# A change to a kernel

A Trainium2 kernel in raw Bass for eight cores. Each change is traced through the code before it is run; then its result is given, and at the end why.

## The inputs

From the reference program:

~~~python
D_MODEL = 1024
BATCH = 1
SEQ = 512
DEPTH = 1
HEAD_DIM = 64
MIX_WIDTH = D_MODEL
FOX_WIDTH = MIX_WIDTH // 2
NSA_WIDTH = MIX_WIDTH - FOX_WIDTH
FOX_HEADS = FOX_WIDTH // HEAD_DIM
NSA_HEADS = NSA_WIDTH // HEAD_DIM
NSA_KV_HEADS = 2
NSA_GROUP = NSA_HEADS // NSA_KV_HEADS
NSA_KV_WIDTH = NSA_KV_HEADS * HEAD_DIM
Q_BLOCK = 128
CMP_BLOCK = 32
CMP_STRIDE = 16
CMP_HIDDEN = 2 * HEAD_DIM
SLC_BLOCK = 64
N_SELECT = 16
WINDOW = 512
ROPE_THETA = 10000.0
RMS_EPS = 1e-6
SLC_RATIO = SLC_BLOCK // CMP_STRIDE
CMP_PAD_LEFT = CMP_BLOCK // CMP_STRIDE - 1
N_OVERLAP = (SLC_BLOCK + CMP_BLOCK) // CMP_STRIDE - 1
IN_SPLITS = (FOX_WIDTH, FOX_WIDTH, FOX_WIDTH, FOX_HEADS, FOX_WIDTH,
             NSA_WIDTH, NSA_KV_WIDTH, NSA_KV_WIDTH, NSA_KV_WIDTH, NSA_KV_WIDTH,
             NSA_KV_WIDTH, NSA_KV_WIDTH, 3 * NSA_HEADS, NSA_WIDTH)
IN_WIDTH = 4 * FOX_WIDTH + FOX_HEADS + 2 * NSA_WIDTH + 6 * NSA_KV_WIDTH + 3 * NSA_HEADS
kernel_name = 'hybrid_fox_nsa_block'
def setup_inputs(seed: int = 0) -> dict:
    key = jax.random.key(seed)
    ks = jax.random.split(key, 16)
    f32 = jnp.float32
    def nrm(k, shape, fan_in):
        return jax.random.normal(k, shape, f32) * (fan_in ** -0.5)
    flat = CMP_BLOCK * HEAD_DIM
    return {
        'x': jax.random.normal(ks[0], (BATCH, SEQ, D_MODEL), f32),
        'c': jax.random.normal(ks[1], (BATCH, D_MODEL), f32),
        'g_pre': 1.0 + 0.05 * jax.random.normal(ks[2], (DEPTH, D_MODEL), f32),
        'g_post': 1.0 + 0.05 * jax.random.normal(ks[3], (DEPTH, D_MODEL), f32),
        'w_ada': nrm(ks[4], (DEPTH, D_MODEL, 3 * D_MODEL), D_MODEL),
        'b_ada': 0.01 * jax.random.normal(ks[5], (DEPTH, 3 * D_MODEL), f32),
        'w_in': nrm(ks[6], (DEPTH, D_MODEL, IN_WIDTH), D_MODEL),
        'b_forget': jax.random.uniform(ks[7], (DEPTH, FOX_HEADS), f32, 3.0, 6.0),
        'w_cmp_k1': nrm(ks[8], (DEPTH, flat, CMP_HIDDEN), flat),
        'w_cmp_k2': nrm(ks[9], (DEPTH, CMP_HIDDEN, HEAD_DIM), CMP_HIDDEN),
        'w_cmp_v1': nrm(ks[10], (DEPTH, flat, CMP_HIDDEN), flat),
        'w_cmp_v2': nrm(ks[11], (DEPTH, CMP_HIDDEN, HEAD_DIM), CMP_HIDDEN),
        'pe_cmp_k': 0.1 * jax.random.normal(ks[12], (DEPTH, CMP_BLOCK, HEAD_DIM), f32),
        'pe_cmp_v': 0.1 * jax.random.normal(ks[13], (DEPTH, CMP_BLOCK, HEAD_DIM), f32),
        'w_out': nrm(ks[14], (DEPTH, MIX_WIDTH, D_MODEL), MIX_WIDTH),
    }
def setup_inputs(seed=0):
    import zlib
    import numpy as np
    out = dict(_drawn_inputs(seed))
    spreads = {}
    factors = {'b_ada': 4.216, 'pe_cmp_k': 8.0, 'pe_cmp_v': 3.267}
    for name, (base, spread) in spreads.items():
        noise = np.random.default_rng([zlib.crc32(name.encode()), seed]).standard_normal(out[name].shape)
        drawn = base * np.exp(spread * noise) if base else spread * noise
        out[name] = jnp.asarray(drawn.astype(out[name].dtype))
    for name, factor in factors.items():
        out[name] = (out[name] * factor).astype(out[name].dtype)
    return out
~~~

## The kernel

This version passes the check below. Parts that the changes do not touch are left out, as marked.

~~~python
from contextlib import ExitStack
import concourse.bass as bass
from concourse import mybir
F32 = mybir.dt.float32
R32 = mybir.dt.float32r
ALU = mybir.AluOpType
ACT = mybir.ActivationFunctionType
AX_X = mybir.AxisListType.X
NCORES = 8
P = 128
SEQ = 512
DM = 1024
HD = 64
OWN = SEQ // NCORES
NT = SEQ // P
KD = DM // P
FOX_W = DM // 2
FOX_H = FOX_W // HD
NSA_H = FOX_H
NPAIR = FOX_H // 2
KV_W = 2 * HD
CMP_BLOCK, CMP_STRIDE = 32, 16
NCMP = (SEQ - CMP_BLOCK) // CMP_STRIDE + 1
NC = NCMP + 1
KC = CMP_BLOCK * HD // P
XW = SEQ + OWN
EPS = 1e-6
NEG = -1.0e30
QSCALE = HD ** -0.5
C_FQ, C_FK, C_FV, C_FF = 0, FOX_W, 2 * FOX_W, 3 * FOX_W
C_FZ = C_FF + FOX_H
C_NQ = C_FZ + FOX_W
C_KC = C_NQ + FOX_W
C_VC, C_KS, C_VS, C_KW, C_VW = (C_KC + i * KV_W for i in range(1, 6))
C_NG = C_KC + 6 * KV_W
C_NZ = C_NG + 3 * NSA_H
V_C, V_GPRE, V_BSHIFT, V_BSCALE, V_PEK, V_PEV, V_END = 0, 8, 16, 24, 32, 64, 96
K_ID, K_PAIR, K_CMASK, K_END = 0, P, 2 * P, 2 * P + NC
T_KC, T_KS, T_KW, T_VC, T_FK0, T_FK1 = range(6)
W6 = 6 * P
VN_W = 2 * KV_W + FOX_H
W2ND = 2 * P + VN_W
UNITS = []
# ... lines 44 to 49 left out
UNIT = {u: n for n, u in enumerate(UNITS)}
WIDTH = dict(ada=1024, w6=W6, wq=1024, w2nd=W2ND, w1k=1024, w1v=1024, fv=FOX_W, gate=1024, wz=1024, wo=1024)
NRAW = 11
SPLIT = [u for u in UNITS if u[0] in ("w6", "w2nd", "fv")]
SPLITN = {u: n for n, u in enumerate(SPLIT)}
NSPLIT = 4
XPARTS = ((0, 2), (2, 4), (4, 6), (6, 7), (7, 8))
XPIECE = (0, 0, 1, 1, 2, 2, 3, 4)
INST = [(2 * j + g, b) for j in range(2) for b in range(2) for g in range(2)] + [(j, None) for j in range(NPAIR)]
NI = len(INST)
N_NSA = 2 * NPAIR
def landed(u):
    return 16 * (UNIT[u] // NRAW + 1)
def core_program(nc, d):
    with ExitStack() as ctx:
        def sb(name, shape, dt=F32, scope=None):
            return (scope or ctx).enter_context(nc.sbuf_tensor(name, shape, dt))
        def sem(name):
            return ctx.enter_context(nc.semaphore(name))
        bank = [ctx.enter_context(nc.psum_tensor(f"bank{i}", [P, 512], F32)) for i in range(8)]
        ADA_BANK, MISC_BANK, RSTD_BANK, AWAKE_BANK = bank[6], bank[7], bank[5], bank[4]
        OWN_SUM, OWN_RSTD = MISC_BANK[0:OWN, 2 * P:2 * P + 1], MISC_BANK[:, 2 * P + OWN:2 * P + 2 * OWN]
        Q_BANK, NG_BANK, Z_BANK = bank[6], bank[7], bank[2]
        S_BANK, PT_BANK, ON_BANK, C_BANK = bank[4:6], bank[6], bank[7], bank[3]
        OF_BANK, YT_BANK, G_BANK, OUT_BANK = (bank[0], bank[3]), bank[1], bank[7], (bank[2], bank[4])
        ZT_BANK = bank[0][:, 256:512]
# ... lines 76 to 113 left out
        pc = sb("pc", [P, NPAIR, NC])
        pcs = sb("pcs", [P, 3, NPAIR])
        pcT = sb("pcT", [P, P])
        negm = sb("negm", [P, 2])
        rowsum = sb("rowsum", [P, NI])
        rinv = sb("rinv", [P, NI])
        ssq = sb("ssq", [P, 3])
        rstd_o = sb("rstd_o", [P, 1])
        mhalf = sb("mhalf", [P, NT + 1])
        rows = sb("rows", [P, 2, 512])
        xres = sb("xres", [P, 512])
        yT = sb("yT", [P, NPAIR, P])
        sz = sb("sz", [P, 512])
        with ExitStack() as early:
            xT = sb("xT", [P, KD, SEQ], F32, early)
            rstd = sb("rstd", [P, SEQ], F32, early)
            own_sq = sb("own_sq", [P, OWN], F32, early)
            ada_sb = sb("ada_sb", [P, 2 * P], F32, early)
            ada_col = sb("ada_col", [P, 2], F32, early)
            var = sb("var", [P, NT + 1], F32, early)
            rstd_col = sb("rstd_col", [P, NT + 1], F32, early)
            ident32 = sb("ident32", [P, 32], F32, early)
            with ExitStack() as stats:
                sq_even = sb("sq_even", [P, 2, SEQ], F32, stats)
                sq_odd = sb("sq_odd", [P, 2, SEQ], F32, stats)
            x_own = sb("x_own", [P, KD, OWN], F32, early)
            h32 = sb("h32", [P, SEQ], F32, early)
        with ExitStack() as mid:
            t_swap = sb("t_swap", [P, 3, SEQ], F32, mid)
            k32 = sb("k32", [P, 3, SEQ], F32, mid)
            B = sb("B", [P, 2, KC, 2, NCMP], F32, mid)
            qa = sb("qa", [P, NPAIR, HD], F32, mid)
            qb = sb("qb", [P, NPAIR, HD], F32, mid)
        with ExitStack() as late:
            prob = sb("prob", [P, 2, SEQ], F32, late)
            pT = sb("pT", [P, 2, SEQ], F32, late)
            vf = sb("vf", [P, NT, FOX_W], F32, late)
            y = sb("y", [P, 2 * NPAIR, HD], F32, late)
            gg = sb("gg", [P, 512], F32, late)
            gacc = sb("gacc", [P, 1024], F32, late)
            o_sb = sb("o_sb", [P, 512], F32, late)
            fz = sb("ff_z", [FOX_H, SEQ], F32, late)
            fe = sb("ff_e", [FOX_H, SEQ], F32, late)
        ctx.enter_context(nc.sbuf_tensor("region", [P, 7680], F32))
        with ExitStack() as ffs:
            mask_raw = sb("mask_raw", [P, SEQ], F32, ffs)
            selm_raw = sb("selm_raw", [P, NPAIR + 1, P], F32, ffs)
        fc = sb("ff_c", [FOX_H, SEQ])
        cum_hi0 = sb("cum_hi0", [FOX_H, SEQ], R32)
        raw_landed = [sem(f"raw_landed{i}") for i in range(NRAW)]
        cols_in, kon_in, cs_in, small_in, mask_in, rows_in, xres_in, ng_in, xo_in = (sem(n) for n in (
            "cols_in", "kon_in", "cs_in", "small_in", "mask_in", "rows_in", "xres_in", "ng_in", "xo_in"))
        x_in = [sem(f"x_in{i}") for i in range(len(XPARTS))]
        fills_done, consts_done = sem("fills_done"), sem("consts_done")
        even_done, odd_done, sq_summed, ident_in, osq_own = (sem(n) for n in (
            "even_done", "odd_done", "sq_summed", "ident_in", "osq_own"))
        var_ready, var_done, root_done, rstd_ready, rstd_done = (sem(n) for n in (
            "var_ready", "var_done", "root_done", "rstd_ready", "rstd_done"))
        tanhc_done, silc_done = sem("tanhc_done"), sem("silc_done")
        ada_ready, ada_copied, col_ready, mod_done, xn_done = (sem(n) for n in (
            "ada_ready", "ada_copied", "col_ready", "mod_done", "xn_done"))
        h_hi_done, own_done, h32_done, h_cut = (sem(n) for n in ("h_hi_done", "own_done", "h32_done", "h_cut"))
        hi_done, split_done, split_used = sem("hi_done"), sem("split_done"), sem("split_used")
        acc_ready, acc_copied, fk_lo_done = sem("acc_ready"), sem("acc_copied"), sem("fk_lo_done")
        fk_ready, fk_hi_done = sem("fk_ready"), sem("fk_hi_done")
        swapped, cos_done = sem("swapped"), sem("cos_done")
        sin_done, k32_done, nk_hi_done, nk_done = (sem(n) for n in ("sin_done", "k32_done", "nk_hi_done", "nk_done"))
        q_used, ng_ready, ng_tanh, gates_done = (sem(n) for n in ("q_used", "ng_ready", "ng_tanh", "gates_done"))
        qfox_done, qnsa_done, qT_ready, q_hi_done, q_cut = (sem(n) for n in (
            "qfox_done", "qnsa_done", "qT_ready", "q_hi_done", "q_cut"))
        kw_sin_done, bv_done, bk_done = sem("kw_sin_done"), sem("bv_done"), sem("bk_done")
        hid_mid, hid_rows, hid_copied, hid_ready, hid_tanh, hid_done, hid4_done = (sem(n) for n in (
            "hid_mid", "hid_rows", "hid_copied", "hid_ready", "hid_tanh", "hid_done", "hid4_done"))
        kc2_ready, kcb_hi_done, kcb_done, vc2_ready, vcz_done = (sem(n) for n in (
            "kc2_ready", "kcb_hi_done", "kcb_done", "vc2_ready", "vcz_done"))
        vn_ready, vn_act, vn_dve, fv_ready, fv_act, fv_dve = (sem(n) for n in (
            "vn_ready", "vn_act", "vn_dve", "fv_ready", "fv_act", "fv_dve"))
        ffT_ready, ff_abs, ff_e, ff_ln, ff_cum, ff_hi, ff_hi0, ff_lo = (sem(n) for n in (
            "ffT_ready", "ff_abs", "ff_e", "ff_ln", "ff_cum", "ff_hi", "ff_hi0", "ff_lo"))
        sc_ready, c_masked, c_shift, c_exp, c_prob, pcT_ready, pcT_copied = (sem(n) for n in (
            "sc_ready", "c_masked", "c_shift", "c_exp", "c_prob", "pcT_ready", "pcT_copied"))
        s_ready, max_done, exp_done, pt_ready, pt_copied, pv_done = (sem(n) for n in (
            "s_ready", "max_done", "exp_done", "pt_ready", "pt_copied", "pv_done"))
        cmp_ready, y_mixed = sem("cmp_ready"), sem("y_mixed")
        gate_acc, g_ready, gg_done = sem("gate_acc"), sem("g_ready"), sem("gg_done")
        z_used, z_tanh, sz_done, zT_ready, yn_done = (sem(n) for n in ("z_used", "z_tanh", "sz_done", "zT_ready", "yn_done"))
        y_done, yT_ready, yT_done, o_ready = (sem(n) for n in ("y_done", "yT_ready", "yT_done", "o_ready"))
        osq_done, osum_ready, ovar_done, orstd_done, omul_done, o_done, stored = (sem(n) for n in (
            "osq_done", "osum_ready", "ovar_done", "orstd_done", "omul_done", "o_done", "stored"))
        dve_own = sem("dve_own")
        ident = kon[:, K_ID:K_ID + P]
        released = {}
        for _k in range(KD):
            released["ada", 2 * _k], released["ada", 2 * _k + 1] = (ada_ready, _k + 1), (ada_ready, _k + 1)
            released["wq", _k] = (q_used, _k + 1)
            released["gate", _k] = (gate_acc, _k + 1)
            released["wz", _k] = (z_used, _k + 1)
        for _w, kind in enumerate(("w1k", "w1v")):
            released[kind, 0] = (hid_mid, _w + 1)
            released[kind, 1] = (hid_rows, _w + 1)
        for u in SPLIT:
            released[u] = (split_done, SPLITN[u] + 1)
        def wait_split_slot(eng, n):
            if n >= NSPLIT:
                eng.wait_ge(split_used, n - NSPLIT + 1)
        def block_inputs(eng, which, done):
            pe0 = (V_PEK, V_PEV)[which]
            for g in range(2):
                rows_g = slice(HD * g, HD * g + HD)
                for par in range(2):
                    if which == 0:
                        src = bass.AP(tensor=k32, offset=HD * g * 3 * SEQ + T_KC * SEQ + par,
                                      ap=[[3 * SEQ, HD], [2, KC], [CMP_STRIDE, NCMP]])
                    else:
                        src = bass.AP(tensor=bank[T_VC], offset=HD * g * 512 + par,
                                      ap=[[512, HD], [2, KC], [CMP_STRIDE, NCMP]])
                    pe = vecT[rows_g, pe0 + KC * par:pe0 + KC * par + KC].unsqueeze(2).to_broadcast([HD, KC, NCMP])
# ... lines 231 to 235 left out
        def _(sp):
            for i, (k0, k1) in enumerate(XPARTS):
                sp.dma_start(xT[:, k0:k1, :], d["xT"][:, k0:k1, 0:SEQ]).then_inc(x_in[i], 16)
            for n, u in enumerate(UNITS):
                if n >= NRAW:
# ... lines 241 to 244 left out
                if u == ("w6", 5):
                    sp.wait_ge(var_done, NT)
                    sp.dma_start(x_own[:, :, :], d["xT"][:, :, SEQ:XW]).then_inc(xo_in, 16)
                if u == ("w6", 7):
                    sp.dma_start(kon[:, P:K_END], d["consts"][:, P:K_END]).then_inc(kon_in, 16)
# ... lines 250 to 259 left out
                    sp.dma_start(selm_raw[:, :, :], d["selm"]).then_inc(mask_in, 16)
                if u == ("gate", 7):
                    sp.dma_start(rows[:, :, :], d["rows"]).then_inc(rows_in, 16)
                    sp.dma_start(xres[:, :], d["x_own"]).then_inc(xres_in, 16)
            sp.wait_ge(o_done, 1)
            sp.dma_start(d["out"], o_sb[:, :]).then_inc(stored, 16)
            sp.wait_ge(stored, 16)
        @block.gpsimd
        def _(pool):
            pool.memset(ones[:, :], 1.0).then_inc(fills_done, 1)
            pool.memset(mhalf[:, :], -0.5).then_inc(fills_done, 1)
            pool.memset(q_bd[:, :, :], 0.0).then_inc(fills_done, 1)
            pool.memset(vcz[:, :, :], 0.0).then_inc(fills_done, 1)
            pool.memset(hid[:, :, :], 0.0).then_inc(fills_done, 1)
            pool.memset(hsum[:, :], 0.0).then_inc(fills_done, 1)
            pool.wait_ge(fills_done, 2)
            for m in (0, 2):
                pool.wait_ge(var_done, m + 2)
                pool.tensor_tensor(rstd_col[:, m:m + 2], var[:, m:m + 2], mhalf[:, m:m + 2], ALU.pow).then_inc(root_done, 1)
            def low(n):
                u = SPLIT[n]
                w = WIDTH[u[0]]
                pool.wait_ge(hi_done, n + 1)
                s = n % NSPLIT
                pool.tensor_tensor(w_lo[:, s, 0:w], raw[:, UNIT[u] % NRAW, 0:w], w_hi[:, s, 0:w].bitcast(F32),
                                   ALU.subtract).then_inc(split_done, 1)
            def sine(i):
                pool.wait_ge(cs_in, 32)
                pool.wait_ge(swapped, 4 * i + 4)
                pool.tensor_tensor(t_swap[:, i, :], t_swap[:, i, :], cs[:, 1, :], ALU.mult).then_inc(sin_done, 1)
            for n in range(7):
                low(n)
            pool.wait_ge(var_done, NT + 1)
            pool.tensor_tensor(rstd_col[0:OWN, NT:NT + 1], var[0:OWN, NT:NT + 1], mhalf[0:OWN, NT:NT + 1], ALU.pow)\
                .then_inc(root_done, 1)
            low(7)
            sine(T_KC)
            sine(T_KS)
            for n in range(KD, KD + 4):
                low(n)
            pool.wait_ge(k32_done, 1)
            pool.wait_ge(sin_done, 2)
            block_inputs(pool, 0, bk_done)
            for n in range(KD + 4, len(SPLIT)):
                low(n)
            pool.wait_ge(ovar_done, 1)
            pool.tensor_tensor(rstd_o[:, :], ssq[:, 2:3], mhalf[:, 0:1], ALU.pow).then_inc(orstd_done, 1)
        @block.scalar
        def _(act):
            act.dma_start(vecT[:, :], d["vec_cols"]).then_inc(cols_in, 16)
            act.dma_start(ident, d["consts"][:, 0:P]).then_inc(ident_in, 16)
            act.wait_ge(cols_in, 16)
            act.activation(silc[:, 1, :], vecT[:, V_C:V_C + KD], ACT.Tanh, scale=0.5).then_inc(tanhc_done, 1)
            for j in range(KD // 2):
                act.wait_ge(x_in[XPIECE[2 * j]], 16)
                if j >= 2:
                    act.wait_ge(sq_summed, 2 * j - 3)
                act.activation(sq_even[:, j % 2, :], xT[:, 2 * j, :], ACT.Square).then_inc(even_done, 1)
            def high(n):
                u = SPLIT[n]
                w = WIDTH[u[0]]
                act.wait_ge(raw_landed[UNIT[u] % NRAW], landed(u))
                wait_split_slot(act, n)
                act.activation(w_hi[:, n % NSPLIT, 0:w], raw[:, UNIT[u] % NRAW, 0:w], ACT.Copy).then_inc(hi_done, 1)
            for c in range(KD):
                high(c)
                act.wait_ge(xn_done, c + 1)
                act.wait_ge(mod_done, 2 * c + 2)
                n = SEQ // 2 if c == 0 else SEQ
                act.activation(h_hi[:, c, 0:n], xT[:, c, 0:n], ACT.Identity, bias=shift[:, c:c + 1], scale=amul[:, c:c + 1])\
                   .then_inc(h_hi_done, 1)
                if c == 0:
                    act.activation(rstd[:, :], RSTD_BANK[:, :], ACT.Copy).then_inc(rstd_done, 1)
                if c == 5:
                    act.wait_ge(xo_in, 16)
                    act.activation(sq_odd[:, 0, :].rearrange("p (k t) -> p k t", k=KD), x_own[:, :, :], ACT.Square)\
                       .then_inc(osq_own, 1)
            act.wait_ge(own_done, 1)
            def swap_quarters(i):
                act.wait_ge(acc_ready, i + 1)
                for q in range(4):
                    act.activation(t_swap[32 * q:32 * q + 32, i, :], bank[i][32 * (q ^ 1):32 * (q ^ 1) + 32, :], ACT.Copy)\
                       .then_inc(swapped, 1)
            swap_quarters(T_KC)
            for j in range(2):
                if j == 0:
                    act.wait_ge(acc_ready, T_FK0 + 1)
                else:
                    act.wait_ge(split_used, KD)
                act.activation(fk_hi[:, j, :], bank[T_FK0 + j][:, :], ACT.Copy).then_inc(acc_copied, 1)
            swap_quarters(T_KS)
            high(8)
            high(9)
            high(10)
            high(11)
            def q_high(half):
                act.wait_ge(qT_ready, half + 1)
                n = (NPAIR, 2)[half]
                act.activation(q_hi[:, 4 * half:4 * half + n, :].rearrange("p j e -> p (j e)"),
                               bank[6 + half][:, 0:n * P], ACT.Copy, scale=(1.0, -1.0)[half]).then_inc(q_hi_done, 1)
            def nk_high(b):
                act.wait_ge(k32_done, b + 2)
                act.activation(nk_hi[:, b, :], k32[:, T_KS + b, :], ACT.Copy).then_inc(nk_hi_done, 1)
            def hid_copy(which):
                act.wait_ge(hid_rows, which + 1)
                for h in range(2):
                    r = slice(HD * h, HD * h + 2 * NCMP)
                    act.activation(hsum[r, :], bank[7][r, 0:P], ACT.Copy).then_inc(hid_copied, 1)
            def hid_act(which):
                act.wait_ge(hid_ready, which + 1)
                if which:
                    act.wait_ge(kc2_ready, 1)
                act.activation(hid[:, :, 0:NCMP], bank[7][:, 0:2 * NCMP].rearrange("p (g n) -> p g n", g=2),
                               ACT.Tanh, scale=0.5).then_inc(hid_tanh, 1)
            act.wait_ge(fills_done, 6)
            act.wait_ge(q_used, KD)
            for h in range(2):
# ... lines 377 to 417 left out
            def pT_copy(s):
                act.wait_ge(pt_ready, s + 1)
                if s >= 2:
                    act.wait_ge(pv_done, s - 1)
                act.activation(pT[:, s % 2, :], PT_BANK[:, :], ACT.Copy).then_inc(pt_copied, 1)
            def yT_copy(n):
                act.wait_ge(yT_ready, max(n, 1))
                act.activation(yT[:, n, :], YT_BANK[:, n * P:n * P + P], ACT.Copy, scale=0.5).then_inc(yT_done, 1)
            for s in range(NI + 1):
                if s >= 1:
                    pT_copy(s - 1)
                if s == 1:
                    act.wait_ge(pcT_ready, 1)
                    act.activation(pcT[:, :], PT_BANK[:, 0:P], ACT.Copy).then_inc(pcT_copied, 1)
                if s < NI:
                    act.wait_ge(max_done, s + 1)
                    if s >= 2:
                        act.wait_ge(pt_ready, s - 1)
                    src, sign = (prob[:, s % 2, :], -1.0) if s < N_NSA else (S_BANK[s % 2][:, :], 1.0)
                    act.activation(prob[:, s % 2, :], src, ACT.Exp, bias=negm[:, s % 2:s % 2 + 1], scale=sign,
                                   accum_out=rowsum[:, s:s + 1]).then_inc(exp_done, 1)
                if 18 + s < len(SPLIT):
                    high(18 + s)
                if s == 2:
                    act.wait_ge(ff_abs, 1)
                    act.activation(fe[:, :], fe[:, :], ACT.Exp, scale=-1.0).then_inc(ff_e, 1)
                    act.wait_ge(ff_e, 1)
                    act.activation(fe[:, :], fe[:, :], ACT.Ln, bias=1.0).then_inc(ff_ln, 1)
                if s == 5:
                    act.wait_ge(ff_cum, 1)
                    act.activation(cum_hi0[:, :], fc[:, :], ACT.Copy, scale=-1.0).then_inc(ff_hi0, 1)
                    act.activation(mask_f[HD:HD + FOX_H, :], fc[:, :], ACT.Copy, scale=-1.0).then_inc(ff_hi, 1)
                if s == N_NSA - 1:
                    for m in range(2):
                        act.wait_ge(fv_ready, m + 1)
                        act.activation(vf[:, m, :], bank[m][:, :], ACT.Copy).then_inc(fv_act, 1)
                if s == N_NSA + 2:
                    act.wait_ge(z_used, KD)
                    act.activation(sz[:, :], Z_BANK[:, :], ACT.Tanh, scale=0.5).then_inc(z_tanh, 1)
                if s == N_NSA + 2:
                    yT_copy(0)
                    yT_copy(1)
            for n in range(2, NPAIR):
                yT_copy(n)
            for half in range(2):
                act.wait_ge(o_ready, half + 1)
                act.activation(o_sb[:, 256 * half:256 * half + 256], OUT_BANK[half][:, 0:256], ACT.Square,
                               accum_out=ssq[:, half:half + 1]).then_inc(osq_done, 1)
        @block.vector
        def _(dve):
            def link(ins):
                link.n += 1
                ins.then_inc(dve_own, 1)
                dve.wait_ge(dve_own, link.n)
            link.n = 0
            dve.wait_ge(ident_in, 16)
            link(dve.tensor_reduce(ident32[:, :], ident.rearrange("p (g t) -> p t g", g=4), AX_X, ALU.add))
            dve.wait_ge(cols_in, 16)
            dve.tensor_scalar(bscale1[:, :], vecT[:, V_BSCALE:V_BSCALE + KD], 1.0, None, ALU.add)
            dve.wait_ge(tanhc_done, 1)
            link(dve.scalar_tensor_tensor(silc[:, 0, :], silc[:, 1, :], 1.0, vecT[:, V_C:V_C + KD], ALU.add, ALU.mult))
            dve.tensor_scalar(silc[:, 0, :], silc[:, 0, :], 0.5, None, ALU.mult).then_inc(silc_done, 1)
            for j in range(KD // 2):
                dve.wait_ge(x_in[XPIECE[2 * j + 1]], 16)
                if j >= 2:
                    dve.wait_ge(sq_summed, 2 * j - 2)
                x_odd = xT[:, 2 * j + 1, :]
                dve.tensor_tensor(sq_odd[:, j % 2, :], x_odd, x_odd, ALU.mult).then_inc(odd_done, 1)
            def ada_copy(c):
                dve.wait_ge(ada_ready, c + 1)
                dve.tensor_copy(ada_sb[:, :], ADA_BANK[:, 0:2 * P]).then_inc(ada_copied, 1)
            dve.wait_ge(var_ready, 1)
            for m in range(NT):
                dve.tensor_tensor_reduce(out=sq_even[:, 0, 32 * m:32 * m + 32], in0=bank[0][:, 32 * m:32 * m + 32], in1=ident32[:, :],
                                         scale=1.0 / DM, scalar=EPS, op0=ALU.mult, op1=ALU.add,
                                         accum_out=var[:, m:m + 1]).then_inc(var_done, 1)
            dve.wait_ge(silc_done, 1)
            def normalise(c):
                dve.wait_ge(rstd_done, 1)
                dve.tensor_tensor(xT[:, c, :], xT[:, c, :], rstd[:, :], ALU.mult).then_inc(xn_done, 1)
            def modulation(c):
                dve.wait_ge(col_ready, c + 1)
                link(dve.tensor_reduce(ada_col[:, :], MISC_BANK[:, 0:2 * P].rearrange("p (i j r) -> p i j r", i=2, j=4)[:, :, :, 0],
                                       AX_X, ALU.add))
                dve.tensor_scalar(shift[:, c:c + 1], ada_col[:, 0:1], vecT[:, V_BSHIFT + c:V_BSHIFT + c + 1], None,
                                  ALU.add).then_inc(mod_done, 1)
                dve.tensor_scalar(amul[:, c:c + 1], ada_col[:, 1:2], bscale1[:, c:c + 1],
                                  vecT[:, V_GPRE + c:V_GPRE + c + 1], ALU.add, ALU.mult).then_inc(mod_done, 1)
            def cut_h(c):
                dve.wait_ge(mod_done, 2 * c + 2)
                dve.wait_ge(xn_done, c + 1)
                if c == 0:
                    n = SEQ // 2
                    dve.scalar_tensor_tensor(h_hi[:, 0, n:SEQ], xT[:, 0, n:SEQ], amul[:, 0:1], shift[:, 0:1].to_broadcast([P, SEQ - n]),
                                             ALU.mult, ALU.add).then_inc(h_hi_done, 1)
                dve.tensor_scalar(h32[:, :], xT[:, c, :], amul[:, c:c + 1], shift[:, c:c + 1], ALU.mult, ALU.add).then_inc(h32_done, 1)
                dve.wait_ge(h32_done, c + 1)
                dve.wait_ge(h_hi_done, c + 2)
                dve.tensor_tensor(h_lo[:, c, :], h32[:, :], h_hi[:, c, :].bitcast(F32), ALU.subtract).then_inc(h_cut, 1)
            dve.wait_ge(rstd_ready, 1)
            dve.tensor_tensor(xT[:, 0, :], xT[:, 0, :], RSTD_BANK[:, :], ALU.mult).then_inc(xn_done, 1)
            ada_copy(0)
            for c in range(KD):
                modulation(c)
                cut_h(c)
                if c + 1 < KD:
                    normalise(c + 1)
                    ada_copy(c + 1)
                if c == 5:
                    dve.wait_ge(osq_own, 1)
                    dve.tensor_reduce(own_sq[:, :], sq_odd[:, 0, :].rearrange("p (k t) -> p t k", k=KD), AX_X, ALU.add)\
                       .then_inc(osq_own, 1)
                elif c == 6:
                    dve.wait_ge(var_ready, 2)
                    dve.tensor_scalar(var[0:OWN, NT:NT + 1], OWN_SUM, 1.0 / DM, EPS, ALU.mult, ALU.add).then_inc(var_done, 1)
            dve.wait_ge(xo_in, 16)
            dve.wait_ge(rstd_ready, 2)
            link(dve.tensor_tensor(x_own[:, :, :], x_own[:, :, :], OWN_RSTD.unsqueeze(1).to_broadcast([P, KD, OWN]), ALU.mult))
            link(dve.tensor_tensor(x_own[:, :, :], x_own[:, :, :], amul[:, :].unsqueeze(2).to_broadcast([P, KD, OWN]), ALU.mult))
            dve.tensor_tensor(h_own[:, :, :], x_own[:, :, :], shift[:, :].unsqueeze(2).to_broadcast([P, KD, OWN]), ALU.add)\
               .then_inc(own_done, 1)
            def rope_cos(i):
                dve.wait_ge(cs_in, 32)
                dve.wait_ge(swapped, 4 * i + 4)
                dve.tensor_tensor(k32[:, i, :], bank[i][:, :], cs[:, 0, :], ALU.mult).then_inc(cos_done, 1)
            def rope_sum(i):
                dve.wait_ge(sin_done, i + 1)
                dve.wait_ge(cos_done, i + 1)
                dve.tensor_tensor(k32[:, i, :], k32[:, i, :], t_swap[:, i, :], ALU.add).then_inc(k32_done, 1)
# ... lines 547 to 573 left out
            def q_low(half):
                dve.wait_ge(q_hi_done, half + 1)
                n = (NPAIR, 2)[half]
                s = slice(4 * half, 4 * half + n)
                dve.scalar_tensor_tensor(q_lo[:, s, :].rearrange("p j e -> p (j e)"), bank[6 + half][:, 0:n * P], (1.0, -1.0)[half],
                                         q_hi[:, s, :].rearrange("p j e -> p (j e)").bitcast(F32), ALU.mult, ALU.subtract)\
                   .then_inc(q_cut, 1)
            def hid_dve(which):
                dve.wait_ge(hid_tanh, which + 1)
                dve.scalar_tensor_tensor(hid[:, :, 0:NCMP], hid[:, :, 0:NCMP], 1.0,
                                         bank[7][:, 0:2 * NCMP].rearrange("p (g n) -> p g n", g=2), ALU.add, ALU.mult)\
                   .then_inc(hid_done, 1)
# ... lines 586 to 588 left out
            def nk_low(b):
                dve.wait_ge(nk_hi_done, b + 1)
                dve.tensor_tensor(nk_lo[:, b, :], k32[:, T_KS + b, :], nk_hi[:, b, :].bitcast(F32), ALU.subtract)\
                   .then_inc(nk_done, 1)
# ... lines 593 to 616 left out
            for m in range(2, NT):
                if m < NT - 1:
                    dve.wait_ge(vn_ready, m + 1)
                else:
                    dve.wait_ge(split_used, 2 * KD)
                dve.tensor_copy(vnf[:, m, :], bank[m][:, 0:VN_W]).then_inc(vn_dve, 1)
# ... lines 623 to 634 left out
            def compressed_rest():
                dve.wait_ge(c_exp, 1)
                link(dve.tensor_reduce(pcs[:, 1, :], pc[:, :, :], AX_X, ALU.add))
                link(dve.tensor_scalar(pcs[:, 1, :], pcs[:, 1, :], 1e-30, None, ALU.max))
                link(dve.reciprocal(pcs[:, 2, :], pcs[:, 1, :]))
                dve.wait_ge(gates_done, 1)
                g = gates[:, :].rearrange("p (i b) -> p i b", b=3)[:, :, 0]
                link(dve.tensor_tensor(pcs[:, 2, :], pcs[:, 2, :], g, ALU.mult))
                dve.tensor_tensor(pc[:, :, :], pc[:, :, :], pcs[:, 2, :].unsqueeze(2).to_broadcast([P, NPAIR, NC]),
                                  ALU.mult).then_inc(c_prob, 1)
            def forget_logits():
                dve.wait_ge(small_in, 64)
                dve.wait_ge(ffT_ready, 1)
                link(dve.tensor_scalar(fz[:, :], bank[7][0:FOX_H, :], bf[:, 0:1], None, ALU.add))
                dve.scalar_tensor_tensor(fe[:, :], fz[:, :], -1.0, fz[:, :], ALU.mult, ALU.max).then_inc(ff_abs, 1)
            def forget_sigmoids():
                dve.wait_ge(ff_ln, 1)
                link(dve.scalar_tensor_tensor(fz[:, :], fz[:, :], 0.0, fe[:, :], ALU.min, ALU.subtract))
                link(dve.memset(fe[:, :], 1.0))
            def forget_sums():
                dve.tensor_tensor_scan(fc[:, :], fe[:, :], fz[:, :], 0.0, ALU.mult, ALU.add).then_inc(ff_cum, 1)
            def gate_add(k):
                u = ("gate", k)
                dve.wait_ge(raw_landed[UNIT[u] % NRAW], landed(u))
                src = raw[:, UNIT[u] % NRAW, :]
                if k == 0:
                    dve.tensor_scalar(gacc[:, :], src, silc[:, 0, 0:1], None, ALU.mult).then_inc(gate_acc, 1)
                    return
                dve.wait_ge(gate_acc, k)
                dve.scalar_tensor_tensor(gacc[:, :], src, silc[:, 0, k:k + 1], gacc[:, :], ALU.mult, ALU.add)\
                   .then_inc(gate_acc, 1)
# ... lines 666 to 687 left out
            def gated_nsa():
                dve.wait_ge(yT_done, 2)
                dve.wait_ge(zT_ready, 1)
                yn = yT[:, 0:2, :].rearrange("p n t -> p (n t)")
                dve.tensor_tensor(yn, yn, ZT_BANK, ALU.mult).then_inc(yn_done, 1)
            def gated_fox(half):
                dve.wait_ge(exp_done, N_NSA + 2 * half + 2)
                r = slice(N_NSA + 2 * half, N_NSA + 2 * half + 2)
                link(dve.reciprocal(rinv[:, r], rowsum[:, r]))
                dve.wait_ge(pv_done, N_NSA + 2 * half + 2)
                for i in (2 * half, 2 * half + 1):
                    last = dve.scalar_tensor_tensor(y[:, i, :], OF_BANK[half][:, HD * i:HD * i + HD],
                                                    rinv[:, N_NSA + i:N_NSA + i + 1], sz[:, HD * i:HD * i + HD],
                                                    ALU.mult, ALU.mult)
                last.then_inc(y_done, 1)
            for s in range(NI):
# ... lines 704 to 707 left out
                if b is None:
                    dve.tensor_reduce(negm[:, s % 2:s % 2 + 1], S_BANK[s % 2][:, :], AX_X, ALU.max, negate=True)\
                       .then_inc(max_done, 1)
                else:
                    if s >= 2:
                        dve.wait_ge(pt_ready, s - 1)
# ... lines 714 to 728 left out
                if s == N_NSA - 1:
                    for m in range(2, NT):
                        if m < NT - 1:
                            dve.wait_ge(fv_ready, m + 1)
                        else:
                            dve.wait_ge(split_used, 3 * KD)
                        dve.tensor_copy(vf[:, m, :], bank[m][:, :]).then_inc(fv_dve, 1)
# ... lines 736 to 759 left out
            dve.scalar_tensor_tensor(o_sb[:, :], o_sb[:, :], rstd_o[:, 0:1], xres[:, :], ALU.mult, ALU.add)\
               .then_inc(o_done, 1)
        @block.tensor
        def _(pe):
            def mm3(dst, l_hi, l_lo, r_hi, r_lo, start, stop):
                pe.matmul(dst, l_hi, r_hi, start=start, stop=False)
                pe.matmul(dst, l_hi, r_lo, start=False, stop=False)
                return pe.matmul(dst, l_lo, r_hi, start=False, stop=stop)
            def wait_raw(u):
                pe.wait_ge(raw_landed[UNIT[u] % NRAW], landed(u))
                return raw[:, UNIT[u] % NRAW, :]
            def wait_split(u):
                pe.wait_ge(split_done, SPLITN[u] + 1)
                return SPLITN[u] % NSPLIT
            def spread_roots(ms):
                for m in ms:
                    last = pe.matmul(RSTD_BANK[:, m * P:m * P + P], rstd_col[:, m:m + 1].to_broadcast([P, P]), ident,
                                     start=True, stop=True)
                return last
            def ada_half(c, half):
                w = wait_raw(("ada", 2 * c + half))
                for j in range(4):
                    k = 4 * half + j
                    last = pe.matmul(ADA_BANK[32 * j:32 * j + 32, 0:2 * P], silc[:, 0, k:k + 1].to_broadcast([P, 32]),
                                     w[:, 256 * j:256 * j + 256], start=(half == 0), stop=(half == 1))
                return last
            def ada(c):
                pe.wait_ge(ada_copied, c)
                ada_half(c, 0)
                ada_half(c, 1).then_inc(ada_ready, 1)
            def columns(c):
                pe.wait_ge(ada_copied, c + 1)
                if c:
                    pe.wait_ge(mod_done, 2 * c)
                if c == 7:
                    pe.wait_ge(var_done, NT + 1)
                for i in range(2):
                    last = pe.transpose(MISC_BANK[:, i * P:i * P + P], ada_sb[:, i * P:i * P + P], ident)
                last.then_inc(col_ready, 1)
            def keep_awake(n):
                pe.wait_ge(fills_done, 3)
                for _ in range(n):
                    pe.matmul(AWAKE_BANK[:, 0:P], q_bd[:, 0, :], q_bd[:, 0, :], start=True, stop=True)
            def square_sums(src, first, last_one):
                for g in range(4):
                    last = pe.matmul(bank[0][32 * g:32 * g + 32, 0:P], ones[:, 0:32],
                                     src.rearrange("p (m g t) -> p g m t", m=NT, g=4)[:, g], start=first, stop=last_one)
                return last
            def own_sums():
                pe.wait_ge(osq_own, 2)
                pe.wait_ge(mod_done, 14)
                pe.matmul(OWN_SUM, own_sq[:, :], ones[:, 0:1], start=True, stop=True).then_inc(var_ready, 1)
            def own_spread():
                pe.wait_ge(root_done, 3)
                pe.wait_ge(mod_done, 16)
                pe.matmul(OWN_RSTD, rstd_col[0:OWN, NT:NT + 1].to_broadcast([OWN, P]), kon[0:OWN, K_ID:K_ID + OWN],
                          start=True, stop=True).then_inc(rstd_ready, 1)
            pe.wait_ge(fills_done, 3)
            keep_awake(12)
            for j in range(KD // 2):
                pe.wait_ge(even_done, j + 1)
                square_sums(sq_even[:, j % 2, :], j == 0, False).then_inc(sq_summed, 1)
                pe.wait_ge(odd_done, j + 1)
                last = square_sums(sq_odd[:, j % 2, :], False, j == KD // 2 - 1)
                if j < KD // 2 - 1:
                    last.then_inc(sq_summed, 1)
                    keep_awake(2)
                else:
                    last.then_inc(var_ready, 1)
            pe.wait_ge(ident_in, 16)
            pe.wait_ge(silc_done, 1)
            keep_awake(2)
            ada_half(0, 0)
            pe.wait_ge(root_done, 1)
            spread_roots(range(2))
            pe.wait_ge(root_done, 2)
            spread_roots(range(2, NT)).then_inc(rstd_ready, 1)
            ada_half(0, 1).then_inc(ada_ready, 1)
            columns(0)
            keep_awake(4)
            for c in range(2):
                pe.wait_ge(hi_done, c + 1)
                pe.wait_ge(h_hi_done, c + 2)
                for i in range(6):
                    if c == 0 and i == 5:
                        pe.wait_ge(rstd_done, 1)
                    pe.matmul(bank[i][:, :], w_hi[:, c, i * P:i * P + P], h_hi[:, c, :], start=(c == 0), stop=False)
                ada(c + 1)
                s = wait_split(("w6", c))
                for i in range(6):
                    pe.matmul(bank[i][:, :], w_lo[:, s, i * P:i * P + P], h_hi[:, c, :], start=False, stop=False)
                    if i == 3:
                        columns(c + 1)
                pe.wait_ge(h_cut, c + 1)
                for i in range(6):
                    last = pe.matmul(bank[i][:, :], w_hi[:, s, i * P:i * P + P], h_lo[:, c, :], start=False, stop=False)
                last.then_inc(split_used, 1)
            ada(3)
            for c in range(2, KD):
                s = wait_split(("w6", c))
                pe.wait_ge(h_cut, c + 1)
                for i in range(6):
                    w = slice(i * P, i * P + P)
                    last = mm3(bank[i][:, :], w_hi[:, s, w], w_lo[:, s, w], h_hi[:, c, :], h_lo[:, c, :], False, c == KD - 1)
                    if c == KD - 1 and i < 5:
                        last.then_inc(acc_ready, 1)
                    if c == 2 and i == 0:
                        columns(3)
                    if c + 2 < KD and i == 2:
                        ada(c + 2)
                    if c == 5 and i == 3:
                        own_sums()
                    if c == 6 and i == 3:
                        own_spread()
                    if c + 2 < KD and i == 5:
                        columns(c + 2)
                last.then_inc(split_used, 1)
            def gate_columns(k):
                return pe.matmul(NG_BANK[0:OWN, 0:3 * NSA_H], h_own[:, k, :], wng[:, k, :], start=(k == 0), stop=(k == KD - 1))
            def own_tokens(kind, k, dst, used):
                w = wait_raw((kind, k))
                for h in range(2):
                    last = pe.matmul(dst[HD * h:HD * h + HD, :], h_own[:, k, :], w[:, 512 * h:512 * h + 512],
                                     start=(k == 0), stop=(k == KD - 1))
                last.then_inc(used, 1)
            def z_part(*ks):
                pe.wait_ge(fv_dve, 1)
                for k in ks:
                    own_tokens("wz", k, Z_BANK, z_used)
# ... lines 889 to 897 left out
            def q_transposes(half):
                pe.wait_ge(qfox_done, 2)
                pe.wait_ge(qnsa_done, 1)
                if half:
                    pe.wait_ge(ng_tanh, 2)
                    for n in range(NPAIR):
                        for g in range(2):
                            r = slice(HD * g, HD * g + HD)
                            last = pe.matmul(bank[7][r, HD * n:HD * n + HD], q_n[r, n, :], kon[r, K_ID + HD * g:K_ID + HD * g + HD],
                                             start=True, stop=True)
                else:
                    for p in range(NPAIR):
                        last = pe.transpose(bank[6][:, p * P:p * P + P], q_bd[:, p, :], ident)
                last.then_inc(qT_ready, 1)
            def hidden(which):
                kind = "w1k" if which == 0 else "w1v"
                pe.wait_ge(bk_done, 4)
                pe.wait_ge(bv_done, 4)
                if which == 0:
                    pe.wait_ge(q_cut, 2)
                else:
                    pe.wait_ge(hid_done, 1)
                for kk in range(KC):
# ... lines 921 to 929 left out
            def hidden_sum(which):
                pe.wait_ge(hid_copied, 2 * which + 2)
                pe.matmul(bank[7][:, 0:2 * NCMP], hsum[:, :], kon[:, K_PAIR:K_PAIR + 2 * NCMP], start=True, stop=True)\
                  .then_inc(hid_ready, 1)
            def compressed_keys():
                pe.wait_ge(small_in, 64)
                pe.wait_ge(hid_done, 1)
                pe.wait_ge(q_cut, 2)
                pe.matmul(bank[6][:, 0:2 * NC], w2k[:, :, :].rearrange("p a n -> p (a n)"),
                          hid[:, :, :].rearrange("p g n -> p (g n)"), start=True, stop=True).then_inc(kc2_ready, 1)
            def compressed_values():
                pe.wait_ge(hid4_done, 2)
                pe.wait_ge(kcb_done, 2)
                for g in range(2):
                    last = pe.matmul(bank[6][:, HD * g:HD * g + HD],
                                     hid4[:, g, :, :].rearrange("p i n -> p (i n)"), w2v[:, :],
                                     start=True, stop=True)
                last.then_inc(vc2_ready, 1)
# ... lines 948 to 961 left out
            def fox_key_tiles(k, s):
                for j in range(2):
                    if k == 0:
                        pe.wait_ge(fk_lo_done, j + 1)
                    w = slice(j * P, j * P + P)
                    last = mm3(bank[4 + j][:, :], w_hi[:, s, w], w_lo[:, s, w], h_hi[:, k, :], h_lo[:, k, :],
                               k == 0, k == KD - 1)
                    if k == KD - 1:
                        last.then_inc(fk_ready, 1)
                return last
            for k in range(KD):
                s = wait_split(("w2nd", k))
                if k < KD - 1:
                    value_tiles(k, s)
                    fox_key_tiles(k, s).then_inc(split_used, 1)
                else:
                    fox_key_tiles(k, s)
                    value_tiles(k, s).then_inc(split_used, 1)
# ... lines 980 to 993 left out
            def forget_transposes():
                pe.wait_ge(vn_act, 2)
                pe.wait_ge(vn_dve, 2)
                pe.wait_ge(hid_done, 2)
                for m in range(NT):
                    last = pe.transpose(bank[7][0:FOX_H, m * P:m * P + P], vnf[:, m, 2 * KV_W:VN_W], ident)
                last.then_inc(ffT_ready, 1)
# ... lines 1001 to 1008 left out
            def native_scores(s):
# ... lines 1010 to 1012 left out
                if s == 0:
                    pe.wait_ge(c_masked, 2)
                else:
                    pe.wait_ge(max_done, s)
                for n, (q, k) in enumerate(((q_hi, nk_hi), (q_lo, nk_hi), (q_hi, nk_lo))):
# ... lines 1018 to 1022 left out
            def scores(s):
                i, b = INST[s]
                pe.wait_ge(consts_done, 4)
                pe.wait_ge(ff_hi, 1)
                pe.wait_ge(ff_lo, 1)
                if s < N_NSA + 2:
                    pe.wait_ge(max_done, s - 1)
                else:
                    pe.wait_ge(exp_done, s - 1)
                dst = S_BANK[s % 2][:, :]
                mm3(dst, q_hi[:, i, :], q_lo[:, i, :], fk_hi[:, i, :], fk_lo[:, i, :], True, False)
                pe.matmul(dst, selm_r[:, i, :], mask_f[:, :], start=False, stop=True).then_inc(s_ready, 1)
            def transposes(s):
                pe.wait_ge(exp_done, s + 1)
                if s == 0:
                    pe.wait_ge(vcz_done, NPAIR)
                else:
                    pe.wait_ge(pt_copied, s)
                if s == 1:
                    pe.wait_ge(pcT_copied, 1)
                for kt in range(NT):
                    last = pe.transpose(PT_BANK[:, kt * P:kt * P + P], prob[:, s % 2, kt * P:kt * P + P], ident)
                last.then_inc(pt_ready, 1)
# ... lines 1046 to 1068 left out
            def compressed_products():
                pe.wait_ge(pcT_copied, 1)
                pe.wait_ge(vcz_done, NPAIR)
                pe.wait_ge(fv_dve, 2)
                pe.matmul(C_BANK[:, 0:NPAIR * HD], pcT[:, :], vcz[:, :, :].rearrange("p i e -> p (i e)"), start=True, stop=True)\
                  .then_inc(cmp_ready, 1)
# ... lines 1075 to 1088 left out
            def gate_sum():
                pe.wait_ge(gate_acc, KD)
                pe.wait_ge(y_mixed, 1)
                for h in range(2):
                    last = pe.matmul(G_BANK[HD * h:HD * h + HD, :], ones[:, 0:HD], gacc[:, 512 * h:512 * h + 512],
                                     start=True, stop=True)
                last.then_inc(g_ready, 1)
            def native_transposes():
                pe.wait_ge(y_mixed, 1)
                pe.wait_ge(fv_act, 2)
                for n in range(2):
                    for g in range(2):
                        for a in range(2):
                            r = slice(HD * a, HD * a + HD)
                            last = pe.matmul(YT_BANK[r, n * P + HD * g:n * P + HD * g + HD], y[r, NPAIR + 2 * n + g, :],
                                             kon[r, K_ID + HD * a:K_ID + HD * a + HD], start=True, stop=True)
                last.then_inc(yT_ready, 1)
            def gate_transposes():
                pe.wait_ge(sz_done, 1)
                for n in range(2):
                    last = pe.transpose(ZT_BANK[:, n * P:n * P + P], sz[:, 256 + n * P:256 + n * P + P], ident)
                last.then_inc(zT_ready, 1)
            def y_transposes(n):
                pe.wait_ge(y_done, n - 1)
                pe.wait_ge(yT_done, n)
                p = 2 * n - NPAIR
                pe.transpose(YT_BANK[:, n * P:n * P + P], y[:, p:p + 2, :].rearrange("p j e -> p (j e)"), ident)\
                  .then_inc(yT_ready, 1)
            def project(k, halves=(0, 1)):
                w = wait_raw(("wo", k))
                if k < 4:
                    pe.wait_ge(yn_done, 1)
                else:
                    pe.wait_ge(yT_done, k // 2 + 1)
                pe.wait_ge(sz_done, 1)
# ... lines 1124 to 1187 left out
def _rope_tables(np):
    inv = (1.0 / (np.float32(10000.0) ** (np.arange(0, HD, 2, dtype=np.float32) / np.float32(HD)))).astype(np.float32)
    ang = np.arange(SEQ, dtype=np.float32)[:, None] * inv[None, :]
    return np.cos(ang).astype(np.float32), np.sin(ang).astype(np.float32)
def _core_constants(np, core):
# ... lines 1193 to 1201 left out
    kon[:, K_PAIR:K_PAIR + P] = np.tile(np.eye(OWN), (2, 2))
# ... lines 1203 to 1206 left out
def _selectors(np):
    s = np.zeros((P, NPAIR + 1, P), np.float32)
    s[0:OWN] = np.tile(np.eye(OWN, dtype=np.float32), (1, 2))[:, None, :]
    for j in range(NPAIR):
        for a in range(2):
            s[[HD + 2 * j + a, 96 + 2 * j + a], j, HD * a:HD * a + HD] = 1.0
    return s
def kernel(**inputs):
# ... lines 1215 to 1221 left out
    def cols(*parts):
        return cont(np.concatenate([chunks(w_in[:, c0:c0 + w]) for c0, w in parts], 2))
    def paired(c_fox, c_nsa):
        order = []
        for h in range(2):
            order += [(c_fox + (2 * j + h) * HD, HD) for j in range(NPAIR)]
            order += [(c_nsa + (NPAIR * h + i) * HD, HD) for i in range(NPAIR)]
        return cols(*order)
# ... lines 1230 to 1234 left out
    for grp in (1, 0):
        for g in range(2):
            for h in range(2):
                first, second = ((2 * (2 * g) + h, 2 * (2 * g + 1) + h) if grp == 0
                                 else (2 * g + NPAIR * h, 2 * g + 1 + NPAIR * h))
                wo.append(np.concatenate([heads_out[grp, first], heads_out[grp, second]]))
    w1 = lambda w: cont(w.reshape(2, KC // 2, P, P).transpose(0, 2, 1, 3).reshape(2, P, 1024))
    ng = w_in[:, C_NG:C_NG + 3 * NSA_H]
    xT = x.T.reshape(KD, P, SEQ).transpose(1, 0, 2)
    cos, sin = _rope_tables(np)
    positions = lambda v: np.tile(v.reshape(KC, 2, HD).transpose(2, 1, 0).reshape(HD, 2 * KC), (2, 1))
    row_pair = lambda v: np.repeat(v.reshape(2, 1, 512), OWN, 1).reshape(P, 512)
    given = dict(
# ... lines 1248 to 1257 left out
        rope_k=cont(np.stack([np.tile(cos.T, (4, 1)), np.concatenate([-sin.T, sin.T, -sin.T, sin.T])], 1)),
        selm=_selectors(np))
    maps = []
    for core in range(NCORES):
        own = slice(core * OWN, (core + 1) * OWN)
        m = dict(given)
        m["xT"] = cont(np.concatenate([xT, xT[:, :, own]], 2))
        m["x_own"] = cont(x[own].reshape(OWN, 2, 512).transpose(1, 0, 2).reshape(P, 512))
        m.update(_core_constants(np, core))
        maps.append(m)
    nc = bacc.Bacc("TRN2", target_bir_lowering=False, num_devices=1)
    d = {n: nc.dram_tensor("in_" + n, v.shape, mybir.dt.from_np(v.dtype), kind="ExternalInput").ap() for n, v in maps[0].items()}
    d["out"] = nc.dram_tensor("out", (P, 512), F32, kind="ExternalOutput").ap()
# ... lines 1271 to 1275 left out
~~~

## The check

Each version is built for the chip and then run in the instruction-level simulator with its race detector on. The run must end, and the outputs must be finite and agree with the reference within bounds. A version can fail by a data race, a semaphore race, a deadlock, NaN or inf, wrong values, a read of memory that it has not written, or a refusal by the build. The simulator fills memory that was never written with NaN and refuses most reads of bytes that still belong to an earlier tile.

## Change 1, to the kernel above

~~~diff
--- before.py
+++ after.py
@@ -169,7 +169,7 @@
             "even_done", "odd_done", "sq_summed", "ident_in", "osq_own"))
         var_ready, var_done, root_done, rstd_ready, rstd_done = (sem(n) for n in (
             "var_ready", "var_done", "root_done", "rstd_ready", "rstd_done"))
-        tanhc_done, silc_done = sem("tanhc_done"), sem("silc_done")
+        tanhc_done, silc_done, last_half = sem("tanhc_done"), sem("silc_done"), sem("last_half")
         ada_ready, ada_copied, col_ready, mod_done, xn_done = (sem(n) for n in (
             "ada_ready", "ada_copied", "col_ready", "mod_done", "xn_done"))
         h_hi_done, own_done, h32_done, h_cut = (sem(n) for n in ("h_hi_done", "own_done", "h32_done", "h_cut"))
@@ -315,6 +315,9 @@
                 if j >= 2:
                     act.wait_ge(sq_summed, 2 * j - 3)
                 act.activation(sq_even[:, j % 2, :], xT[:, 2 * j, :], ACT.Square).then_inc(even_done, 1)
+            act.wait_ge(x_in[XPIECE[KD - 1]], 16)
+            act.wait_ge(sq_summed, 4)
+            act.activation(sq_odd[:, 1, SEQ // 2:SEQ], xT[:, KD - 1, SEQ // 2:SEQ], ACT.Square).then_inc(last_half, 1)
             def high(n):
                 u = SPLIT[n]
                 w = WIDTH[u[0]]
@@ -481,8 +484,9 @@
                 dve.wait_ge(x_in[XPIECE[2 * j + 1]], 16)
                 if j >= 2:
                     dve.wait_ge(sq_summed, 2 * j - 2)
-                x_odd = xT[:, 2 * j + 1, :]
-                dve.tensor_tensor(sq_odd[:, j % 2, :], x_odd, x_odd, ALU.mult).then_inc(odd_done, 1)
+                n = SEQ // 2 if j == KD // 2 - 1 else SEQ
+                x_odd = xT[:, 2 * j + 1, 0:n]
+                dve.tensor_tensor(sq_odd[:, j % 2, 0:n], x_odd, x_odd, ALU.mult).then_inc(odd_done, 1)
             def ada_copy(c):
                 dve.wait_ge(ada_ready, c + 1)
                 dve.tensor_copy(ada_sb[:, :], ADA_BANK[:, 0:2 * P]).then_inc(ada_copied, 1)
@@ -815,15 +819,18 @@
                 pe.matmul(OWN_RSTD, rstd_col[0:OWN, NT:NT + 1].to_broadcast([OWN, P]), kon[0:OWN, K_ID:K_ID + OWN],
                           start=True, stop=True).then_inc(rstd_ready, 1)
             pe.wait_ge(fills_done, 3)
-            keep_awake(12)
+            keep_awake(17)
             for j in range(KD // 2):
                 pe.wait_ge(even_done, j + 1)
                 square_sums(sq_even[:, j % 2, :], j == 0, False).then_inc(sq_summed, 1)
                 pe.wait_ge(odd_done, j + 1)
+                if j == KD // 2 - 1:
+                    pe.wait_ge(last_half, 1)
                 last = square_sums(sq_odd[:, j % 2, :], False, j == KD // 2 - 1)
                 if j < KD // 2 - 1:
                     last.then_inc(sq_summed, 1)
-                    keep_awake(2)
+                    if j < KD // 2 - 2:
+                        keep_awake(2)
                 else:
                     last.then_inc(var_ready, 1)
             pe.wait_ge(ident_in, 16)
~~~

### Trace

1. Hunks in order.
   - Semaphore list: adds `last_half` beside `tanhc_done, silc_done`.
   - Scalar: after the four even squares it waits on `x_in[XPIECE[KD - 1]]` and `sq_summed` 4, then writes `sq_odd[:, 1, 256:512]` from `xT[:, 7, 256:512]` and increments `last_half`.
   - Vector: `n` becomes 256 at j = 3, so source and output are columns 0:256, the output in slot 1.
   - Tensor: `keep_awake(12)` becomes 17 (bank 4, `q_bd`). A wait on `last_half` is added at j = 3, and the filler after j = 2 is dropped.

2. Count of `sq_summed`. The tensor queue increments after each even sum, and after each odd sum except the last:
   - even 0 gives 1, odd 0 gives 2;
   - even 1 gives 3, odd 1 gives 4;
   - even 2 gives 5, odd 2 gives 6;
   - even 3 gives 7.

   The diff leaves these increments alone, because `last.then_inc(sq_summed, 1)` still stands under `j < KD // 2 - 1`.

3. May the scalar write of `sq_odd` slot 1 land while the odd 1 sum still reads it? The slots are `j % 2`, so slot 1 is used by j = 1 and j = 3. Its previous reader is the odd 1 sum, which completes at value 4. The new line waits `act.wait_ge(sq_summed, 4)`, and the vector line at j = 3 waits 2*3-2 = 4, the same value. Only one engine increments this semaphore, and matmuls complete in program order, so value 4 means exactly that reader has finished. Closed.

4. Is the older vector write of slot 1 at j = 1 ordered before the new scalar write? That write increments `odd_done` to 2, the tensor queue waits `odd_done, j + 1` = 2 before the odd 1 sum, and the sum gives value 4. The chain runs vector, tensor, scalar.

5. Do the two writers at j = 3 overlap? Vector writes columns 0:256 and scalar 256:512 of `sq_odd[:, 1, :]`, which has 512 columns. Together they cover it without a shared byte. For j = 0, 1, 2 `n` is 512, so those trips are as before. Both j = 3 writers read the same `xT[:, 7]`, in disjoint halves.

6. Input arrival. `XPIECE[7]` is 4, and `XPARTS[4]` is (7, 8). The DMA into `xT[:, 7:8, :]` increments `x_in[4]` by 16 once. The scalar wait for 16 is therefore the full count of the only DMA on that semaphore. The even trip at j = 3 waits `x_in[3]`, which covers chunk 6 only, so the extra wait is needed, and it is present.

7. Reader side. `square_sums(sq_odd[:, 1, :], False, True)` rearranges all 512 columns as (m g t), so each of its four matmuls reads both halves. Ahead of it stand `pe.wait_ge(odd_done, j + 1)` with 4 and `pe.wait_ge(last_half, 1)`. `odd_done` still gets four increments. `last_half` gets one increment from one instruction and has one waiter, so no other increment can satisfy it. The increment sits on the activation itself, so it fires on completion.

8. Could the new scalar waits close a cycle? Scalar at that point needs value 4, which is the odd 1 sum. That sum needs even 0, even 1, odd 0 and odd 1, all issued earlier by scalar and vector; vector's j = 1 trip needs only `x_in[1]`. Vector's j = 3 trip waits 4 and never waits on `last_half`. Tensor waits for `last_half` after its even 3 sum, which needs `even_done` 4, issued by scalar before the new instruction. Scalar's next work, `high(0)`, waits on `raw_landed` and feeds nothing that the square sums need. No cycle.

9. Later overwrite of `xT[:, 7, 256:512]`. Vector writes it in place in `normalise(7)`, a different engine from the new reader. Before any normalising, vector passes `dve.wait_ge(var_ready, 1)`. That increment is attached to the last odd 3 sum, issued after the wait on `last_half`. The new read is thus complete before any vector write to `xT`. Scalar's own later reads of `xT` need no care.

10. Overlaid memory. `x_own` and `h32` reuse the space of the closed `stats` scope. `sq_even` has 1024 floats per partition, `x_own` 512 and `h32` 512, so both lie over `sq_even` and not over `sq_odd`. The `x_own` DMA still waits `var_done, NT`, after `var_ready`. The next visible write into `sq_odd` by name is slot 0 at c == 5, while the new write is in slot 1. The `mid` and `late` tensors also reuse this space, but their writes come after work that depends on `acc_ready` or `own_done`, far downstream of `var_ready`, which follows the only reader of the new bytes. Closed.

11. Are the operands legal and the values the same? Source and destination are fp32 in SBUF, on all 128 partitions, starting at element-aligned columns. `ACT.Square` is already used for the even chunks. Per the Trainium skill's page ScalarE: Activation LUTs, square is generated to a 1 ULP budget, so half a chunk of squares summed over 1024 channels moves the variance negligibly.

12. Filler matmuls. `keep_awake` writes `AWAKE_BANK`, bank 4, columns 0:128, with `start=True, stop=True`. The first real use of bank 4 is `matmul(bank[i][:, :], ..., start=(c == 0))` on the same queue, and that start clears the bits over the whole bank, as the page PSUM — Partial Sum Buffer states. The bank 0 accumulation is untouched by bank 4 starts. The 17 fillers still follow `fills_done` 3, and with three memsets counted `q_bd` is filled. Dropping two fillers at j = 2 removes a `fills_done` wait too, but that value was already reached before the loop. The branch keeps fillers at j = 0 and 1.

13. Name scope. `n` in the vector body is now a local of `_(dve)`. The printed helper `cut_h` assigns its own `n`, and `link.n` is an attribute. The printed vector code reads no outer `n` that would change. Part of the vector block is left out, so it is not judged.

14. Semaphore budget. The printed declarations count to about 135, so one more is 136 against the 256 on the core, of which some are reserved. There is no tensor growth.

15. Weighing. The riskiest new access is the scalar write of `sq_odd[:, 1, 256:512]`, closed before by `act.wait_ge(sq_summed, 4)` and after by `pe.wait_ge(last_half, 1)`. The in-place normalisation of `xT` is closed by `var_ready`. No fault was found in any hunk; the forecast is that the version runs to the end and agrees with the reference.

Verdict before the run: it passes the check (chance of passing: 95 in 100).

### Result

The version passed the check.

## Why change 1 passed

A near version failed with a semaphore race:

~~~text
SemaphoreRace: Activation (I-314) increments semaphore 128:odd_done from 4 to 5 and is not ordered after PE (I-1007)'s wait for it >= 3, which can be met by DVE (I-581) (incremented it to 3) and also by this update: on hardware the wait may pass after either.
~~~

From that version to this one:

~~~diff
--- before.py
+++ after.py
@@ -170,5 +170,5 @@
         var_ready, var_done, root_done, rstd_ready, rstd_done = (sem(n) for n in (
             "var_ready", "var_done", "root_done", "rstd_ready", "rstd_done"))
-        tanhc_done, silc_done = sem("tanhc_done"), sem("silc_done")
+        tanhc_done, silc_done, last_half = sem("tanhc_done"), sem("silc_done"), sem("last_half")
         ada_ready, ada_copied, col_ready, mod_done, xn_done = (sem(n) for n in (
             "ada_ready", "ada_copied", "col_ready", "mod_done", "xn_done"))
@@ -318,5 +318,5 @@
             act.wait_ge(x_in[XPIECE[KD - 1]], 16)
             act.wait_ge(sq_summed, 4)
-            act.activation(sq_odd[:, 1, SEQ // 2:SEQ], xT[:, KD - 1, SEQ // 2:SEQ], ACT.Square).then_inc(odd_done, 1)
+            act.activation(sq_odd[:, 1, SEQ // 2:SEQ], xT[:, KD - 1, SEQ // 2:SEQ], ACT.Square).then_inc(last_half, 1)
             def high(n):
                 u = SPLIT[n]
@@ -824,5 +824,7 @@
                 pe.wait_ge(even_done, j + 1)
                 square_sums(sq_even[:, j % 2, :], j == 0, False).then_inc(sq_summed, 1)
-                pe.wait_ge(odd_done, j + 1 + j // 3)
+                pe.wait_ge(odd_done, j + 1)
+                if j == KD // 2 - 1:
+                    pe.wait_ge(last_half, 1)
                 last = square_sums(sq_odd[:, j % 2, :], False, j == KD // 2 - 1)
                 if j < KD // 2 - 1:
~~~

The easiest place to break is the tensor queue's wait for slot 1 of `sq_odd` at j = 3, which now has two writers. Each writer has its own semaphore: vector brings `odd_done` to 4, and scalar alone raises `last_half`, tested by `pe.wait_ge(last_half, 1)`. Each of these waits can be met only by the writer it names.

The near version put scalar's increment on `odd_done` and waited for `j + 1 + j // 3`, which is 1, 2, 3 and 5. The total of 5 at j = 3 was correct. The fault lies one trip earlier. Scalar starts after `act.wait_ge(sq_summed, 4)`, the odd 1 sum, and nothing orders it after the tensor queue's wait for 3 or after vector's j = 2 square. With `odd_done` at 2, either vector's j = 2 square or scalar's half square can make it 3. The message names that pair: DVE (I-581) and Activation (I-314) against PE (I-1007)'s wait >= 3. On a chip the odd 2 sum could then read slot 0 before vector had finished it, giving wrong variances (not run).

The deciding rule comes from the message: an increment that could meet a wait must be ordered after it or after the increments it counts, or be one of those. The scalar write is also ordered behind slot 1's old reader by `sq_summed` 4.

The trace in hindsight. The forecast was right. Step 7 decided it: "`last_half` gets one increment from one instruction and has one waiter", together with `odd_done` keeping its four vector increments. Step 3 closed the reuse of slot 1 with the correct count of 4. Recounted: `sq_summed` reaches 7, the printed declarations give 135 semaphores and 136 with the new one, and `x_own` plus `h32` take 512 + 512 floats, the size of `sq_even`. The trace did not say what sharing `odd_done` would have broken at j = 2; the near run supplies that. Step 13 left unseen vector lines unjudged, and the pass settles that doubt for the checker.

To carry over. When part of a loop's last write moves to a second engine, check whether its increment can meet an earlier trip's wait on the same semaphore, even if the final total is right; here a separate semaphore removes that.
